# A change to a kernel

A Trainium2 kernel in raw Bass. Each change is traced through the code before it is run; then its result is given, and at the end why.

## The inputs

From the reference program:

~~~python
D_MODEL = 1024
BATCH = 1
SEQ = 512
DEPTH = 1
D_PLE = 256
RWKV_WIDTH = D_MODEL // 2
RWKV_HEAD = 64
RWKV_HEADS = RWKV_WIDTH // RWKV_HEAD
DECAY_LORA = 64
AAA_LORA = 64
GATE_LORA = 128
GN_EPS = RWKV_HEAD * 1e-5
DIFF_WIDTH = D_MODEL // 2
DIFF_HEADS = 4
DIFF_HEAD_DIM = DIFF_WIDTH // DIFF_HEADS // 2
SUBLN_EPS = 1e-5
Q_BLOCK = 128
D_FF = 4 * D_MODEL
NORM_EPS = 1e-6
RWKV_COLS = 3 * RWKV_WIDTH + DECAY_LORA + AAA_LORA + GATE_LORA
ATTN_COLS = 3 * DIFF_WIDTH
GATE_COLS = 2 * D_MODEL
IN_COLS = RWKV_COLS + ATTN_COLS + GATE_COLS
PLE_DIM = 256
EPS = 1e-6
GLA_HEADS = 4
GLA_DK = D_MODEL // 2 // GLA_HEADS
GLA_DV = D_MODEL // GLA_HEADS
GLA_RANK = 16
GLA_TAU = 16.0
GLA_CHUNK = 64
GLA_QK_W = GLA_HEADS * GLA_DK
GLA_V_W = GLA_HEADS * GLA_DV
ATT_GROUPS = ((128, 1), (512, 4), (2048, 16))
ATT_HEADS_PER_GROUP = 4
ATT_HEAD_DIM = 128
N_ATT_GROUPS = len(ATT_GROUPS)
N_ATT_HEADS = N_ATT_GROUPS * ATT_HEADS_PER_GROUP
ATT_W = ATT_HEADS_PER_GROUP * ATT_HEAD_DIM
def setup_inputs(seed=0):
    out = dict(first_inputs(seed))
    for name, value in second_inputs(seed + 1).items():
        if name != "x":
            out[name + "_2"] = value
    return out
def setup_inputs(seed=0):
    import zlib
    import numpy as np
    out = dict(_drawn_inputs(seed))
    spreads = {}
    factors = {'rwkv_w2': 8.0,
     'rwkv_a0': 3.804,
     'rwkv_a2': 4.272,
     'rwkv_k_k': 6.357,
     'rwkv_k_a': 3.326,
     'rwkv_lnx_w': 3.485,
     'rwkv_lnx_b': 8.0,
     'lam_k1': 2.745,
     'lam_k2': 4.305,
     'norm_ple_g': 7.851,
     'ln1_2': 4.016,
     'b_a_2': 3.345,
     'gla_gn_2': 22.068,
     'ln2_2': 12.078,
     'ln3_2': 200.0,
     'ln_f_2': 22.675,
     'p_2': 8.0,
     'w_pp_2': 8.0,
     'w_pg_2': 8.0,
     'rel_bias_2': 6.071}
    for name, (base, spread) in spreads.items():
        noise = np.random.default_rng([zlib.crc32(name.encode()), seed]).standard_normal(out[name].shape)
        drawn = base * np.exp(spread * noise) if base else spread * noise
        out[name] = jnp.asarray(drawn.astype(out[name].dtype))
    for name, factor in factors.items():
        out[name] = (out[name] * factor).astype(out[name].dtype)
    return out
~~~

## The kernel

This version passes the check below. Parts that the changes do not touch are left out, as marked.

~~~python
from contextlib import ExitStack
import numpy as np
import concourse.bass as bass
from concourse import mybir
ACT = mybir.ActivationFunctionType
ALU = mybir.AluOpType
AXX = mybir.AxisListType.X
F32 = mybir.dt.float32
F32R = mybir.dt.float32r
U32 = mybir.dt.uint32
S = 512
D = 1024
# ... lines 13 to 21 left out
P_CONST, P_SMALL, P_SCAN, P_LNW, P_ACC, P_SQ, P_RST, P_RST2, P_T = 0, 1, 2, 3, 4, 5, 6, 7, 8
# ... lines 23 to 33 left out
def constants():
# ... lines 35 to 46 left out
    c = dict(c_ident=np.eye(128), c_masks=np.stack([strict, incl]), c_causal=t[:, None] <= t[None, :], c_alibi=alibi, c_rel=rel)
# ... lines 48 to 62 left out
class Noted:
    def __init__(self, notes):
        self.notes = notes
    def then_inc(self, sem, n):
        self.notes.append(("inc", sem.name, n))
class Stream:
# ... lines 69 to 71 left out
    def wait_ge(self, *events):
        for sem, value in events:
            if self.e is None:
                self.notes.append(("wait", sem, value))
            elif value and self.met.get(sem.name, 0) < value:
                self.met[sem.name] = value
                self.e.wait_ge(sem, value)
    def put(self, ns, call, table=None):
        if self.e is None:
            self.notes.append(("op", ns, table))
            return Noted(self.notes)
        return call(self.e)
    def dma_start(self, out, in_):
        if self.e is None:
            self.notes.append(("dma", self.dma_ns, 4 * int(np.prod(in_.shape))))
            return Noted(self.notes)
        return self.e.dma_start(out, in_)
# ... lines 89 to 108 left out
class Vector(Stream):
# ... lines 110 to 130 left out
    def add_max(self, out, a, b, top):
        return self.put(self.ns(a), lambda e: e.tensor_tensor_reduce(out, a, b, 1.0, NEG, ALU.add, ALU.max, top))
# ... lines 133 to 136 left out
class Pool(Vector):
    base, rate, last = 100, 1 / 3.5, None
    def mark(self, s, *keys):
        up = s.up(*keys)
# ... lines 141 to 144 left out
    def dma_add(self, out, in_):
        if self.e is None:
            self.notes.append(("dma", self.dma_ns, 8 * int(np.prod(in_.shape))))
# ... lines 148 to 154 left out
    def up(self, *keys):
        self.n += 1
        self.k.note(keys, self.sem, self.n)
        return self.sem, 1
    def up16(self, *keys):
        self.n += 16
        self.k.note(keys, self.sem, self.n)
        return self.sem, 16
# ... lines 163 to 168 left out
class Kernel:
# ... lines 170 to 173 left out
        self.pe, self.dv, self.ac = Tensor(196, 60), Vector(140, 60), Scalar(142, 450)
        self.pl, self.sp = Pool(60, 1040), Stream(60, 450)
# ... lines 176 to 179 left out
        self.chunks, self.units, self.need, self.need_lo, self.bank, self.bank_after = [], [], {}, {}, {}, {}
# ... lines 181 to 188 left out
    def sig(self, name):
        if name not in self.sigs:
            self.sigs[name] = Sig(self, self.ctx.enter_context(self.nc.semaphore("s_" + name)))
        return self.sigs[name]
# ... lines 193 to 196 left out
    def at(self, *key):
        if self.rehearsing:
            return key, None
        return self.ev[key]
    def page(self, name, page, shape, dtype=F32, off=0):
        self.names += 1
        return self.nc.alloc_sbuf_tensor_at(f"{name}_{self.names}", shape, dtype, offset=BASE + PAGE * page + off)
    def m(self, name, page, shape, dtype=F32, off=0):
        return self.page(name, P_M + page, shape, dtype, off)
    def small(self, name, *shape):
        n = -(-int(np.prod(shape)) // 8) * 8
        page = 0 if self.smalls[0] + n <= 512 else 1
        t = self.page(name, (P_SMALL, P_END)[page], [128] + list(shape), F32, 4 * self.smalls[page])
        self.smalls[page] += n
        assert self.smalls[page] <= (512, 472)[page]
# ... lines 212 to 222 left out
    def fixed_tiles(self):
        self.ident = self.page("ident", P_CONST, [128, 128])
        self.mask2 = self.page("mask2", P_CONST, [128, 2, 128], off=512)
        self.strict, self.incl = self.mask2[:, 0, :], self.mask2[:, 1, :]
        self.causal = self.page("causal", P_CONST, [128, 128], off=512)
        self.ones = self.page("ones", P_CONST, [128, 128], off=1536)
        self.pvt = self.small("pvt", 112)
        self.scan = self.page("scan", P_SCAN, [128, 512])
        self.lnw = self.page("lnw", P_LNW, [128, 512])
        self.T = [self.page("T", P_T + i, [128, 512]) for i in range(3)]
        self.SQ, self.ACC2 = self.page("SQ", P_SQ, [128, 512]), self.page("ACC2", P_SQ, [128, 512])
        self.ACC = self.page("ACC", P_ACC, [128, 512])
        self.RST, self.RST2 = self.page("RST", P_RST, [128, 512]), self.page("RST2", P_RST2, [128, 512])
        self.SQ2 = self.page("SQ2", P_RST2, [128, 512])
        self.AH, self.AL = self.page("AH", P_SQ, [128, 512], F32R), self.page("AL", P_RST, [128, 512], F32R)
        self.XH, self.XL = self.page("XH", P_XH, [128, 8, 512], F32R), self.page("XL", P_XL, [128, 8, 512], F32R)
        self.XT = self.page("XT", P_XT, [128, 8, 512])
        self.raw = [self.page("raw", P_RAW + 4 * i, [128, 2048]) for i in range(NRAW)]
        self.wh = [self.page("wh", P_WH + 2 * i, [128, 1024], F32R) for i in range(NW)]
        self.wl = [self.page("wl", P_WL + 2 * i, [128, 1024], F32R) for i in range(NW)]
# ... lines 243 to 247 left out
    def chunk(self, w, k0, nk, c0, ncol):
        ci = len(self.chunks)
        raw = self.raw[ci % NRAW][:, 0:nk * ncol].rearrange("p (k n) -> p k n", k=nk)
        self.chunks.append(dict(w=w, k0=k0, nk=nk, c0=c0, ncol=ncol, raw=raw))
        return ci
    def unit(self, src, kk, nn, ready, ci=None, rows=False):
# ... lines 254 to 259 left out
        self.units.append(dict(i=ui, src=src, hi=hi, lo=lo, both=both, kk=kk, nn=nn, ready=ready))
# ... lines 261 to 276 left out
        sp = self.sp
# ... lines 278 to 288 left out
        ac = self.ac
# ... lines 290 to 299 left out
        dv = self.dv
# ... lines 301 to 312 left out
        self.bank[key] = self.ps[b]
# ... lines 314 to 320 left out
        pe, bank = self.pe, self.bank[key]
# ... lines 322 to 337 left out
        pe, bank = self.pe, self.bank[key]
# ... lines 339 to 408 left out
    def pe_dense(self, s):
# ... lines 410 to 419 left out
        self.ring, self.last_use[2] = (0, 1), [("mx", 3, 3, 1)]
# ... lines 421 to 600 left out
        sp, a = self.sp, self.a
# ... lines 602 to 620 left out
        sp, a = self.sp, self.a
# ... lines 622 to 630 left out
    def pe_begin(self, s):
# ... lines 632 to 648 left out
        yield from self.pe_spread(s, "rst0", self.T[2], self.ps[5], ("begin", 5))
# ... lines 650 to 653 left out
    def dv_begin(self, s):
        dv = self.dv
# ... lines 656 to 679 left out
        yield from self.dv_spread(s, "rst0", self.rs, self.T[2])
# ... lines 681 to 702 left out
    def ac_begin(self, s):
        ac, a = self.ac, self.a
# ... lines 705 to 713 left out
        yield from self.ac_spread(s, "rst0", self.RST, self.ps[5])
# ... lines 715 to 717 left out
    def pl_begin(self, s):
# ... lines 719 to 721 left out
        pl.power(self.rs[:, :], self.ms[:, :], self.mhalf[:, 0:4]).then_inc(*pl.mark(s, ("rs", "rst0")))
    def ac_x(self, s):
        ac = self.ac
# ... lines 725 to 729 left out
        dv = self.dv
# ... lines 731 to 742 left out
        ac = self.ac
# ... lines 744 to 747 left out
    def pl_keep(self, s):
        pl = self.pl
        for f in range(8):
            yield
            pl.wait_ge(self.at("begin", f), *([self.at("chunk", 2)] if f else []))
            pl.dma_start(self.scr_x[f], self.XT[:, f, :]).then_inc(*self.sig(f"spill{f}").up16(("scrx", f)))
    def dv_spread(self, s, name, vec, dg):
        dv = self.dv
# ... lines 756 to 761 left out
        pe.wait_ge(self.at("dg", name), self.at(*free))
        for j in range(4):
            i = pe.transpose(bank[:, 128 * j:128 * j + 128], dg[:, 128 * j:128 * j + 128], self.ident[:, :])
        i.then_inc(*s.up(("spT", name)))
    def ac_spread(self, s, name, out, bank, *free):
        ac = self.ac
        yield
        ac.wait_ge(self.at("spT", name), *[self.at(*f) for f in free])
        ac.copy(out[:, :], bank[:, :]).then_inc(*s.up((name,)))
    SEQ = [("rw", 0), ("rw", 1), ("av", 0), ("aqk", 0), ("ga", 0), ("ga", 1), ("aqk", 1), ("ga", 2), ("ga", 3)]
    RW = [12, 13, 0, 1, 4, 5, 8, 9, 2, 3, 6, 7, 10, 11]
    def block1_tiles(self):
        m, page, small, scratch = self.m, self.page, self.small, self.scratch
        self.AR = [m("AR", 2 * i, [128, 2, 512]) for i in range(4)]
        self.BT = [m("BT", 8 + i, [128, 512]) for i in range(4)]
        self.KT = [m("KT", 12 + i, [128, 512]) for i in range(4)]
        self.V = [m("V", 16 + i, [128, 512]) for i in range(4)]
        self.GD, self.WA = m("GD", 20, [128, 512]), m("WA", 25, [128, 512])
        self.ND, self.NO = m("ND", 21, [128, 32, 32]), m("NO", 23, [128, 32, 32])
        self.UC = m("UC", 21, [128, 32, 32])
        self.LW, self.G2 = page("LW", P_SQ, [128, 512]), page("G2", P_RST2, [128, 512])
        self.BON, self.WC = small("BON", 4, 4, 2), small("WC", 4, 8)
        self.kn, self.rn = small("kn", 2, 8), small("rn", 2, 8)
        self.LS = [m("LS", 42 + i, [128, 512], F32R) for i in range(2)]
        self.LD = [m("LD", 44 + i, [128, 512], F32R) for i in range(2)]
        self.LL = m("LL", 46, [128, 512], F32R)
        self.prep_pages = [[m("prep_pages", 26 + 5 * p + x, [128, 512]) for x in range(5)] for p in range(2)]
        self.prep_dg = [self.T[2], self.SQ]
        self.rw_dst = {12: self.WA[:, :], 13: self.GD[:, :]}
        for i in range(4):
            self.rw_dst.update({i: self.AR[i][:, 1, :], 4 + i: self.KT[i][:, :], 8 + i: self.V[i][:, :]})
        self.scr_n, self.scr_u = scratch("scr_n", (32, 4, 32, 32)), scratch("scr_u", (32, 4, 32, 32))
        self.IN, self.IU, self.IW = m("IN", 26, [128, 32, 32]), m("IU", 28, [128, 32, 32]), m("IW", 30, [128, 512])
        self.OAH = [m("OAH", 2 * i, [128, 512], F32R) for i in range(4)]
        self.OAL = [m("OAL", 8 + i, [128, 512], F32R) for i in range(4)]
        self.x["OA"] = [t[:, :] for t in self.OAH], [t[:, :] for t in self.OAL]
        self.W = []
        for p0, out in ((25, self.T[2]), (36, self.SQ)):
            pg = lambda name, n, shape: m(name, p0 + n, shape)
            b = dict(ARB=pg("ARB", 0, [128, 2, 2, 128]), AKR=pg("AKR", 1, [128, 2, 2, 2, 64]), BP=pg("BP", 2, [128, 2, 2, 128]), KP=pg("KP", 3, [128, 2, 2, 128]),
                     VT=pg("VT", 4, [128, 2, 128]), MP=m("MP", p0 + 4, [128, 4, 64], off=1024), X=pg("X", 5, [128, 4, 128]), G=pg("G", 6, [128, 4, 128]),
                     UA=pg("UA", 7, [128, 4, 128]), UB=pg("UB", 8, [128, 2, 2, 128]), NB=pg("NB", 9, [128, 2, 2, 128]), SB=pg("SB", 10, [128, 4, 128]), out=out)
            b["st"] = [small("gst", 4) for _ in range(3)]
            self.W.append(b)
        self.W[0].update(banks=(self.ps[4], self.ps[5]), todo=WORK[0], may=[("inv",), ("su",), ("bonc", 2), ("bonc", 3)])
        self.W[1].update(banks=(self.ps[6], self.ps[7]), todo=WORK[1], may=[("tot", 3, 3), ("l", "OB", 3)])
        self.AV = m("AV", 36, [128, 4, 512])
        self.AQ = [m("AQ", 40 + 2 * i, [128, 2, 512]) for i in range(2)]
        self.AP = [m("AP", 44 + i, [128, 512]) for i in range(4)]
# ... lines 811 to 817 stand in the diff
        self.items = [(h, b) for h in range(4) for b in range(4)]
        self.scr_ga, self.scr_mb = scratch("scr_ga", (8, 128, 512)), scratch("scr_mb", (8, 128, 512))
        self.GA, self.MB = m("GA", 28, [128, 8, 512]), m("MB", 36, [128, 8, 512])
        self.MH, self.ML = m("MH", 12, [128, 8, 512], F32R), m("ML", 20, [128, 8, 512], F32R)
        self.x["MG"] = [self.MH[:, k, :] for k in range(8)], [self.ML[:, k, :] for k in range(8)]
    def tile_uses(self):
        T, use = self.T, self.use
        c = 0
        for what, pr in self.SEQ:
            if what == "rw":
                for n in (self.RW[0:8], self.RW[8:])[pr]:
                    use(("rw", n), T[c % 2], ("col", n))
                    c += 1
            if what == "ga":
                for n in (2 * pr, 2 * pr + 1):
                    use(("ga", n), T[c % 2], ("gad", n))
                    c += 1
        self.last_use[self.AP[3].name], self.last_use[self.scan.name] = [("tot", 3, 3)], [("fb", 3), ("bonc", 2), ("bonc", 3)]
        for n in range(8):
            use(("gb", n), (T[0], T[1], self.AP[3], self.scan)[n % 4], ("mbd", n))
        self.last_use[T[2].name] = [("l", "OA", i) for i in range(4)]
        for n in range(1, 8):
            use(("wo", 0, n), T[n % 2], ("sqa", 0, n))
        self.mlp_uses(0)
        for n in range(8):
            use(("pg", n), T[n % 2], ("xp", n))
        for n in range(1, 8):
            use(("psq", n), T[2], ("sqp", n))
        for n in range(1, 8):
            use(("psq2", n), self.SQ2, ("sqp2", n))
        use(("spB",), T[2], ("spT", "rstB"))
        use(("spC",), T[2], ("spT", "rst2B"))
        for h in range(4):
            for hf in range(2):
                use(("gn", h, hf), T[(2 * h + hf) % 3], ("gfb", h, hf))
        for n in range(8):
            use(("hr", n), T[n % 3], ("l", "OG", n))
        c = 0
        for pr in range(4):
            for n in (2 * pr, 2 * pr + 1):
                use(("gg", n), T[c % 3], ("mb2d", n))
                c += 1
        for pr in range(4):
            for n in (2 * pr, 2 * pr + 1):
                use(("gt", n), T[c % 3], ("mgs", n))
                c += 1
        for n in range(1, 8):
            use(("wo", 1, n), T[n % 2], ("sqa", 1, n))
        self.mlp_uses(1)
# ... lines 867 to 880 left out
    def dv_out1(self, s):
        dv = self.dv
        for what, pr in self.SEQ:
            if what == "rw":
                for n in (self.RW[0:8], self.RW[8:])[pr]:
                    yield
                    dv.wait_ge(self.at("acc", "rw", n), self.at("rst0"), *self.freed("rw", n))
# ... lines 888 to 891 left out
            elif what == "aqk":
                for c in range(2):
                    for i in range(2):
                        h = 2 * pr + i
                        yield
                        dv.wait_ge(self.at("acc", "aqk", c, h), self.at("rst0"), self.at("za", 3))
# ... lines 898 to 928 left out
    def dv_gate(self, s, name, n):
        dv = self.dv
        yield
        rst = {"ga": "rst0", "gb": "rst0", "pg": "rst1", "gg": "rstB", "gt": "rstB", "hr": "rstB"}[name]
# ... lines 933 to 935 left out
        ac, g = self.ac, self.tile[name, n]
# ... lines 937 to 939 left out
    def ac_out1(self, s):
        ac = self.ac
        for what, pr in self.SEQ:
# ... lines 943 to 953 left out
            elif what == "av":
                for j in range(4):
                    yield
                    ac.wait_ge(self.at("acc", "av", j), self.at("rs", "rst0"), self.at("lam"))
# ... lines 958 to 972 left out
        dv = self.dv
# ... lines 974 to 995 left out
    def ac_lora(self, s):
        ac = self.ac
# ... lines 998 to 1010 left out
        ac.wait_ge(self.at("col", 13), *[self.at("scrx", f) for f in range(8)])
        ac.activation(self.GD[:, :], self.GD[:, :], ACT.Sigmoid).then_inc(*s.up(("gd",)))
    def dv_lora(self, s):
        dv = self.dv
# ... lines 1015 to 1023 left out
    def pe_prep(self, s, i):
        self.patient = PATIENCE[2]
        pe, bank = self.pe, self.ps[4 + i % 2]
        pb, cs = self.prep_pages[i % 2][1], slice(128 * i, 128 * i + 128)
        for x, (name, free) in enumerate((("zw", ("abe", i - 2, 1) if i >= 2 else ("pv",) if i == 0 else ("rst0",)), ("za", ("sg", i)))):
# ... lines 1029 to 1058 left out
        ac, bank = self.ac, self.ps[4 + i % 2]
# ... lines 1060 to 1090 left out
    def dv_prep(self, s, i):
        dv, bank, p = self.dv, self.ps[4 + i % 2], i % 2
# ... lines 1093 to 1105 left out
        dv.wait_ge(self.at("rn", i), self.at("ll"), self.at("spT", "rst0"))
# ... lines 1107 to 1149 left out
        sp = self.sp
# ... lines 1151 to 1162 left out
    def dv_inverse(self, s):
        dv, N, U, W = self.dv, self.IN, self.IU, self.IW
# ... lines 1165 to 1168 left out
        for st in range(31):
            yield
            j, n = st + 1, 31 - st
            w = W[:, 0:j * n].rearrange("p (j t) -> p j t", t=n)
            dv.wait_ge(s.now(), self.at("nin"))
            dv.tensor_tensor(w, bc(U[:, 0:j, st], 2, n), bc(N[:, st, st + 1:32], 1, j), ALU.mult).then_inc(*s.up())
            yield
            dv.wait_ge(s.now())
            dv.tensor_tensor(U[:, 0:j, st + 1:32], U[:, 0:j, st + 1:32], w, ALU.add).then_inc(*s.up(("inv",)))
    def halves_of(self, w):
        return [(i, hf) for i in self.W[w]["todo"] for hf in range(2)]
    def pe_worker(self, s, w):
        self.patient = 0
        pe, b, at = self.pe, self.W[w], self.at
# ... lines 1183 to 1185 left out
        for i, hf in self.halves_of(w):
# ... lines 1187 to 1190 left out
            for h, bank in enumerate((B0, B1)):
# ... lines 1192 to 1194 left out
                if last is None:
                    pe.wait_ge(*([at("abe", 2, 1), at("abe", 3, 1)] if w == 0 else [at("l", "OB", 3), at("mx", 3, 3, 1)]))
# ... lines 1197 to 1302 left out
        bank, yc = self.W[w]["banks"][1], self.W[w]["out"]
# ... lines 1304 to 1309 left out
        pl, b, at = self.pl, self.W[w], self.at
# ... lines 1311 to 1333 left out
        ac, b, at = self.ac, self.W[w], self.at
# ... lines 1335 to 1373 left out
    def dv_worker(self, s, w):
        dv, b, at = self.dv, self.W[w], self.at
# ... lines 1376 to 1379 left out
        for i, hf in self.halves_of(w):
# ... lines 1381 to 1409 left out
            else:
                dv.wait_ge(*([at("kb", 2), at("spT", "rst0")] if w == 0 else [at("kb", 3)]))
# ... lines 1412 to 1418 left out
    def dv_group_norm(self, s, w):
        dv, b, at = self.dv, self.W[w], self.at
        out, (st_s, st_v, st_r), bank = b["out"], b["st"], b["banks"][1]
# ... lines 1422 to 1441 left out
            dv.tensor_scalar(st_v[:, :], st_v[:, :], 1.0 / 64, ALU.mult, GN_EPS, ALU.add).then_inc(*s.up(("gms", *me)))
            yield
            dv.wait_ge(at("gr", *me))
            dv.tensor_tensor(heads(yc), heads(yc), bc(st_r[:, :], 2, 64), ALU.mult).then_inc(*s.up())
            yield
            dv.wait_ge(s.now(), at("lnw"))
            dv.tensor_tensor(pairs(yc), pairs(yc), bc(self.lnw[:, 128 * i:128 * i + 128], 1, 2), ALU.mult).then_inc(*s.up())
            yield
            dv.wait_ge(s.now())
            dv.tensor_tensor(yc, yc, bv, ALU.add).then_inc(*s.up(("yf", *me)))
            yield
            dv.wait_ge(at("yab", *me))
            dv.tensor_tensor(bv, bv, bank[:, 256:512], ALU.mult).then_inc(*s.up(("ya", *me)))
            yield
            dv.wait_ge(at("oah", *me))
            dv.tensor_tensor(self.OAL[i][:, hc], bv, self.OAH[i][:, hc].bitcast(F32), ALU.subtract).then_inc(*s.up(("gdone", *me), ("l", "OA", i)))
    def ac_group_norm(self, s, w):
        ac, b, at = self.ac, self.W[w], self.at
        bank, out = b["banks"][1], b["out"]
        yc, bv = out[:, 0:256], out[:, 256:512]
        for i, hf in self.halves_of(w):
            me = (i, hf)
            yield
            ac.wait_ge(at("gyc", *me))
            ac.activation(bank[:, 256:512], yc, ACT.Square).then_inc(*s.up(("gsq", *me)))
            yield
            ac.wait_ge(at("yt", *me))
            ac.activation(bv, bank[:, 0:256], ACT.Identity, bias=self.vec("rwkv_lnx_b", i)).then_inc(*s.up(("yab", *me)))
            yield
            ac.wait_ge(at("ya", *me))
            ac.copy(self.OAH[i][:, 256 * hf:256 * hf + 256], bv).then_inc(*s.up(("oah", *me), ("h", "OA", i)))
    def pl_group_norm(self, s, w):
        pl, st = self.pl, self.W[w]["st"]
        for i, hf in self.halves_of(w):
            yield
            pl.wait_ge(*pl.idle(), self.at("gms", i, hf))
            pl.power(st[2][:, :], st[1][:, :], self.mhalf[:, 0:4]).then_inc(*pl.mark(s, ("gr", i, hf)))
    SCORES_FROM = ("free", "av", 0)
    def attn_pages(self, h, b):
        first = 6 * h + (0, 1, 2, 4)[b]
        return [first, first + 1] if b >= 2 else [first]
    def attn_parts(self, h, b):
        n = 128 * (b + 1)
        pg = [self.AP[p % 4] for p in self.attn_pages(h, b)]
        return [pg[0][:, 0:n], pg[1][:, 0:n] if b >= 2 else pg[0][:, n:2 * n]]
    def page_end(self, p):
        h, q = p // 6, p % 6
        return ("pt", h, (0, 1, 2, 2, 3, 3)[q]) if q in (0, 1, 2, 4) else ("cmb", h, (2, 3)[q == 5])
    def sp_attn(self, s):
# ... lines 1491 to 1498 stand in the diff
        last = [("begin", 6), self.SCORES_FROM]
        for h, b in self.items:
            n = 128 * (b + 1)
            yield
            qk = self.AQ[h % 2]
            pe.wait_ge(self.at("free", "aqk", 1, h), self.at("free", "aqk", 0, h), *[self.at(*e) for e in last])
            for c in range(2):
                rows, bank = slice(64 * c, 64 * c + 64), self.ps[(6, 2)[c]]
                pe.matmul(bank[:, 0:n], qk[rows, 0, 128 * b:128 * b + 128], qk[rows, 1, 0:n], True, True).then_inc(*s.up(("sc", h, b, c)))
            last = [("mx", h, b, 0), ("mx", h, b, 1)]
    def dv_scores(self, s):
        dv = self.dv
        for x, (h, b) in enumerate(self.items):
            n, st, P = 128 * (b + 1), self.st[x % 4], self.attn_parts(h, b)
            for c in range(2):
                bank = self.ps[(6, 2)[c]]
                yield
# ... lines 1516 to 1522 stand in the diff
        ac = self.ac
        for x, (h, b) in enumerate(self.items):
            st, P = self.st[x % 4], self.attn_parts(h, b)
            for c in range(2):
                yield
                ac.wait_ge(self.at("nm", h, b, c))
                ac.activation(P[c], P[c], ACT.Exp, bias=st[:, 2 + c:3 + c], accum=st[:, 4 + c:5 + c]).then_inc(*s.up(("e", h, b)))
    def dv_sums(self, s):
        dv = self.dv
        for x, (h, b) in enumerate(self.items):
            st, P = self.st[x % 4], self.attn_parts(h, b)
            yield
            dv.wait_ge(self.at("e", h, b), self.at("lam"))
            dv.reciprocal(st[:, 6:8], st[:, 4:6]).then_inc(*s.up())
            dv.wait_ge(s.now())
            dv.tensor_scalar(st[:, 7:8], st[:, 7:8], self.nlam[:, :], ALU.mult).then_inc(*s.up())
            dv.wait_ge(s.now())
            dv.tensor_scalar(P[1], P[1], st[:, 7:8], ALU.mult).then_inc(*s.up())
            dv.wait_ge(s.now())
            dv.scalar_tensor_tensor(P[0], P[0], st[:, 6:7], P[1], ALU.mult, ALU.add).then_inc(*s.up(("cmb", h, b)))
    def pe_sums(self, s):
        pe, at, bank, ob = self.pe, self.at, self.ps[7], self.ps[3]
        self.patient = PATIENCE[0]
        free = [("begin", 7)]
        for x in range(17):
            if x < 16:
                h, b = self.items[x]
                P = self.attn_parts(h, b)[0]
                yield
                pe.wait_ge(at("cmb", h, b), *[at(*e) for e in free])
                for k in range(b + 1):
                    t = pe.transpose(bank[:, 128 * k:128 * k + 128], P[:, 128 * k:128 * k + 128], self.ident[:, :])
                t.then_inc(*s.up(("pt", h, b)))
                free = [("pte", h, b)]
            if x:
                h, b = self.items[x - 1]
                pt = self.PT[(x - 1) % 2]
                yield
                pe.wait_ge(at("pte", h, b), *[at("free", "av", j) for j in range(4)])
                if b == 0 and h:
                    pe.wait_ge(at("obn", h - 1))
                for k in range(b + 1):
                    t = pe.matmul(ob[:, 128 * b:128 * b + 128], pt[:, 128 * k:128 * k + 128], self.AV[:, k, 128 * h:128 * h + 128], k == 0 and b == 0, k == b)
                t.then_inc(*s.up(("tot", h, b)))
                if b == 0 and h:
                    yield from self.pe_attn_norm(s, h - 1, free)
                    free = [("l", "OB", h - 1)]
        yield from self.pe_attn_norm(s, 3, free)
    def pe_attn_norm(self, s, h, free):
        pe, bank = self.pe, self.ps[7]
        yield
        pe.wait_ge(self.at("obn", h), *[self.at(*e) for e in free])
        for b in range(4):
            t = pe.transpose(bank[:, 128 * b:128 * b + 128], self.scan[:, 128 * b:128 * b + 128], self.ident[:, :])
        t.then_inc(*s.up(("fb", h)))
    def ac_sums(self, s):
        ac, bank = self.ac, self.ps[7]
        for x, (h, b) in enumerate(self.items):
            n, pt = 128 * (b + 1), self.PT[x % 2]
            yield
            ac.wait_ge(self.at("pt", h, b), *([self.at("tot", *self.items[x - 2])] if x >= 2 else [self.at("scrx", f) for f in range(8)]))
            ac.copy(pt[:, 0:n], bank[:, 0:n]).then_inc(*s.up(("pte", h, b)))
    def ac_attn_norm(self, s):
        ac, sq, ob = self.ac, self.scan, self.ps[3]
        for h in range(4):
            yield
            ac.wait_ge(self.at("tot", h, 3), *([self.at("fb", h - 1)] if h else [self.at(x, i) for x in ("cs", "a") for i in range(4)]))
            ac.activation(sq[:, :], ob[:, :], ACT.Square).then_inc(*s.up(("asq", h)))
            yield
# ... lines 1592 to 1597 stand in the diff
        four = lambda t: t[:, :].rearrange("p (b d) -> p b d", b=4)
        for h in range(4):
            ms, rs = self.o4[h % 2]
            yield
            dv.wait_ge(self.at("asq", h))
            dv.row_sum(ms[:, :], four(sq)).then_inc(*s.up())
            yield
            dv.wait_ge(s.now())
            dv.tensor_scalar(ms[:, :], ms[:, :], 1.0 / 128, ALU.mult, 1e-5, ALU.add).then_inc(*s.up(("ams", h)))
            yield
            dv.wait_ge(self.at("ars", h))
            dv.tensor_tensor(four(sq), four(ob), bc(rs[:, :], 2, 128), ALU.mult).then_inc(*s.up(("obn", h)))
            yield
            dv.wait_ge(self.at("h", "OB", h))
            dv.scalar_tensor_tensor(self.OBL[:, h, :], self.ps[7][:, :], self.sg[:, :], self.OBH[:, h, :].bitcast(F32),
                                    ALU.mult, ALU.subtract).then_inc(*s.up(("l", "OB", h)))
    def pl_attn_norm(self, s):
        pl = self.pl
        for h in range(4):
            ms, rs = self.o4[h % 2]
            yield
            pl.wait_ge(*pl.idle(), self.at("ams", h))
            pl.power(rs[:, :], ms[:, :], self.mhalf[:, 0:4]).then_inc(*pl.mark(s, ("ars", h)))
    def plan_block1(self):
        a, plan = self.a, self.plan
        w = a["w_in"][0]
        plan("rw", w, 0, 8, 1536, 256, "k", 2)
        for name, n in self.SEQ:
            if name == "rw":
                for c in (0, 512, 1024):
                    plan("rw", w, 0, 8, c + 256 * n, 256, "n", 2)
            elif name == "ga":
                plan("ga", w, 0, 8, 3328 + 256 * n, 256, "n", 2)
            elif name == "aqk":
                for c in (0, 512):
                    plan("aqk", w, 0, 8, 1792 + c + 256 * n, 256, "n", 2)
            else:
                for k0 in (0, 4):
                    plan("av", w, k0, 4, 1792 + 1024, 512, "k", 2)
        plan("gb", w, 0, 8, 4352, 256, "n", 2)
        for pr in range(4):
            if pr < 3:
                plan("gb", w, 0, 8, 4352 + 256 * (pr + 1), 256, "n", 2)
            plan("pb", a["w_proj_b"][0], 0, 4, 256 * pr, 256, "n", 1)
        for pr in range(2):
            plan("pa", a["w_proj_a"][0], 0, 4, 512 * pr, 512, "n", 2)
        for pr in range(4):
            plan("wo", a["w_out"][0], 0, 8, 256 * pr, 256, "n", 2)
        self.plan_ff(0, a["w_ff1"][0], a["w_ple"][0])
        for pr in range(4):
            plan("pg", a["w_ple_gate"][0], 0, 8, 256 * pr, 256, "n", 2)
    def plan_ff(self, blk, w1, wp):
# ... lines 1650 to 1652 left out
        def product(g, i):
            q, kind, k = made[i]
            us = [self.unit(self.RB[g][q][:, 2 * h:2 * h + 2, :], 2, 512, ("rb", blk, g, q) if kind == "rb" else ("ts", blk, g, k, h)) for h in range(2)]
            self.f2_units.setdefault((blk, g), []).append(us)
# ... lines 1657 to 1669 left out
        sp = self.sp
# ... lines 1671 to 1674 left out
    def sp_load1(self, s):
        sp = self.sp
# ... lines 1677 to 1682 left out
        for n in (0, 2, 4, 6):
            yield
            sp.wait_ge(self.at("scrx", n), self.at("scrx", n + 1), self.at("acc", "pb", 7))
# ... lines 1686 to 1694 left out
        dv = self.dv
# ... lines 1696 to 1700 left out
        ac = self.ac
# ... lines 1702 to 1706 left out
        dv = self.dv
# ... lines 1708 to 1717 left out
        ac = self.ac
# ... lines 1719 to 1726 left out
        dv = self.dv
# ... lines 1728 to 1734 left out
    def mlp_tiles(self):
# ... lines 1736 to 1743 left out
        self.E = self.page("E", P_SCAN, [128, 4, 256])
# ... lines 1745 to 1748 left out
        self.PPH = [self.page("PPH", p, [128, 512], F32R) for p in (P_SQ, P_RST)]
        self.PPL = [self.page("PPL", p, [128, 512], F32R) for p in (P_RST2, P_T + 2)]
        for n in ("PP0", "PP1"):
            self.x[n] = [t[:, :] for t in self.PPH], [t[:, :] for t in self.PPL]
        self.PLT = self.page("PLT", P_XL, [128, 8, 512])
        self.prows = self.page("prows", P_SCAN, [128, 4, 256])
# ... lines 1755 to 1776 left out
        ac = self.ac
# ... lines 1778 to 1785 left out
        dv, at = self.dv, self.at
# ... lines 1787 to 1819 left out
        pl, at = self.pl, self.at
# ... lines 1821 to 1830 left out
        sp, at = self.sp, self.at
# ... lines 1832 to 1841 left out
        dv = self.dv
# ... lines 1843 to 1857 left out
        ac = self.ac
# ... lines 1859 to 1870 left out
        ac = self.ac
# ... lines 1872 to 1895 left out
        dv = self.dv
# ... lines 1897 to 1906 left out
        ac = self.ac
# ... lines 1908 to 1916 left out
        dv = self.dv
# ... lines 1918 to 1927 left out
        ac = self.ac
# ... lines 1929 to 1935 left out
        ac = self.ac
# ... lines 1937 to 1942 left out
        dv = self.dv
# ... lines 1944 to 1957 left out
        ac = self.ac
# ... lines 1959 to 1963 left out
        dv = self.dv
# ... lines 1965 to 1984 left out
        ac = self.ac
# ... lines 1986 to 1998 left out
        dv = self.dv
# ... lines 2000 to 2029 left out
        dv = self.dv
# ... lines 2031 to 2094 left out
    def block2_tiles(self):
        m, page, small, scratch = self.m, self.page, self.small, self.scratch
# ... lines 2097 to 2102 left out
        self.BI = [page("BI", P_ACC, [128, 4, 256]), page("BI", P_LNW, [128, 4, 128]), page("BI", P_RST2, [128, 4, 128])]
# ... lines 2104 to 2108 left out
        self.GP = [[m("GP", 28 + i, [128, 512]) for i in range(3)], [m("GP", 35, [128, 512]), m("GP", 36, [128, 512]), page("GP", P_LNW, [128, 512])]]
# ... lines 2110 to 2116 left out
        self.P = [m("P", 41, [128, 4, 896]), m("P", 48, [128, 4, 512]), m("P", 52, [128, 4, 512])]
# ... lines 2118 to 2134 left out
        self.lnf = page("lnf", P_SCAN, [128, 1024])
# ... lines 2136 to 2200 left out
        dv = self.dv
# ... lines 2202 to 2219 left out
        for g, (w, after) in enumerate(((256, ("m2",)), (128, ("gq", 3)), (128, ("x2", 7)))):
# ... lines 2221 to 2226 left out
        sp = self.sp
# ... lines 2228 to 2250 left out
        ac = self.ac
# ... lines 2252 to 2256 left out
        dv = self.dv
# ... lines 2258 to 2261 left out
        dv, at = self.dv, self.at
        yield
        bank = self.bank[("ha",)]
# ... lines 2265 to 2309 left out
        ac, at = self.ac, self.at
# ... lines 2311 to 2333 left out
        dv, at = self.dv, self.at
# ... lines 2335 to 2345 left out
        ac, at = self.ac, self.at
# ... lines 2347 to 2355 left out
        dv, at = self.dv, self.at
# ... lines 2357 to 2365 left out
        sp = self.sp
# ... lines 2367 to 2391 left out
        ac, at = self.ac, self.at
# ... lines 2393 to 2413 left out
        dv, at = self.dv, self.at
# ... lines 2415 to 2438 left out
        pe, at, bank = self.pe, self.at, self.gla_bank
# ... lines 2440 to 2480 left out
        ac, at = self.ac, self.at
# ... lines 2482 to 2491 left out
        dv, at = self.dv, self.at
# ... lines 2493 to 2504 left out
    def ac_gla_norm(self, s):
        ac, at = self.ac, self.at
        for h in range(4):
            for hf in range(2):
                x, sq, ob = 2 * h + hf, self.tile["gn", h, hf], self.gla_bank["ob", h, hf]
                st = self.gst[x % 4]
# ... lines 2511 to 2514 left out
                for p in range(2):
                    ac.activation(sq[:, 256 * p:256 * p + 256], ob[:, 256 * p:256 * p + 256], ACT.Square, accum=st[:, p:p + 1]).then_inc(*s.up(("gsq2", h, hf)))
# ... lines 2517 to 2520 left out
        ac = self.ac
# ... lines 2522 to 2524 left out
    def dv_gla_norm(self, s):
        dv, at = self.dv, self.at
        for h in range(4):
            for hf in range(2):
                x, sq, ob = 2 * h + hf, self.tile["gn", h, hf], self.gla_bank["ob", h, hf]
                st = self.gst[x % 4]
                yield
                dv.wait_ge(at("gsq2", h, hf))
                dv.tensor_scalar(st[:, 0:2], st[:, 0:2], 1.0 / 256, ALU.mult, 1e-6, ALU.add).then_inc(*s.up(("gms2", h, hf)))
                yield
                dv.wait_ge(at("gr2", h, hf))
                dv.tensor_tensor(sq[:, :].rearrange("p (j d) -> p j d", j=2), ob[:, :].rearrange("p (j d) -> p j d", j=2),
                                 bc(st[:, 2:4], 2, 256), ALU.mult).then_inc(*s.up(("gob", h, hf)))
    def pl_gla_norm(self, s):
        pl = self.pl
        for h in range(4):
            for hf in range(2):
                st = self.gst[(2 * h + hf) % 4]
                yield
                pl.wait_ge(*pl.idle(), self.at("gms2", h, hf))
                pl.power(st[:, 2:4], st[:, 0:2], self.mhalf[:, 0:2]).then_inc(*pl.mark(s, ("gr2", h, hf)))
# ... lines 2546 to 2550 left out
        pe, at = self.pe, self.at
# ... lines 2552 to 2563 left out
    def dv_dil_scores(self, s):
        dv, at = self.dv, self.at
        for g in range(3):
            P, ST = self.P[g], self.ST[g]
            for h in range(4):
                x, o = 4 * g + h, 0
                for j, ((k0, n), (part, off)) in enumerate(zip(BLOCKS[g], self.dil_parts(g))):
# ... lines 2571 to 2573 left out
                    dv.add_max(P[:, h, o:o + n], bk[:, off:off + n], bi, ST[:, j, h, 0:1]).then_inc(*s.up(("dmx", g, h)))
# ... lines 2575 to 2581 left out
        st = [self.canon, self.ST[1], self.ST[2]]
        yield
        dv.wait_ge(at("canon"), at("dex", 2, 3), s.now())
        dv.tensor_tensor(M[:, :, :], st[0][:, :, :, 0], st[1][:, :, :, 0], ALU.max).then_inc(*s.up())
        dv.wait_ge(s.now())
        dv.tensor_tensor(M[:, :, :], M[:, :, :], st[2][:, :, :, 0], ALU.max).then_inc(*s.up())
        dv.wait_ge(s.now())
        for g in range(3):
            dv.tensor_tensor(E[:, g, :, :], st[g][:, :, :, 0], M[:, :, :], ALU.subtract).then_inc(*s.up(("dE",)))
        yield
        dv.wait_ge(at("dEx"))
        dv.tensor_tensor(dn[:, :, :], E[:, 0, :, :], st[0][:, :, :, 1], ALU.mult).then_inc(*s.up())
        for g in (1, 2):
            dv.wait_ge(s.now())
            dv.tensor_tensor(tm[:, :, :], E[:, g, :, :], st[g][:, :, :, 1], ALU.mult).then_inc(*s.up())
# ... lines 2597 to 2603 left out
    def ac_dil_scores(self, s):
        ac, at = self.ac, self.at
        for g in range(3):
            P, ST = self.P[g], self.ST[g]
            for h in range(4):
                o = 0
                for j, (k0, n) in enumerate(BLOCKS[g]):
                    yield
                    ac.wait_ge(at("dnm", g, h))
                    ac.activation(P[:, h, o:o + n], P[:, h, o:o + n], ACT.Exp, bias=self.NM[(4 * g + h) % 2][:, j:j + 1],
# ... lines 2614 to 2619 left out
        pl, at = self.pl, self.at
# ... lines 2621 to 2633 left out
    def dil_items(self, h):
        items = []
        for g in range(3):
            o = 0
            for j, (k0, n) in enumerate(BLOCKS[g]):
                for x in range(n // 128):
                    items.append((g, j, (k0 // 128 + x) if g == 0 else j, self.P[g][:, h, o + 128 * x:o + 128 * x + 128]))
                o += n
        return items
    def dv_dil_sum(self, s):
        dv, at = self.dv, self.at
        for h in range(4):
            for g in (1, 2, 0):
                o = 0
                for j, (k0, n) in enumerate(BLOCKS[g]):
                    yield
                    w = self.P[g][:, h, o:o + n]
# ... lines 2651 to 2657 left out
        pe, at = self.pe, self.at
# ... lines 2659 to 2677 left out
        ac, at = self.ac, self.at
# ... lines 2679 to 2700 left out
        ac = self.ac
# ... lines 2702 to 2714 left out
        ac = self.ac
# ... lines 2716 to 2722 left out
        dv, at = self.dv, self.at
# ... lines 2724 to 2735 left out
        ac = self.ac
# ... lines 2737 to 2742 left out
        ac = self.ac
# ... lines 2744 to 2749 left out
        dv, at = self.dv, self.at
# ... lines 2751 to 2768 left out
        ac = self.ac
# ... lines 2770 to 2783 left out
        sp = self.sp
# ... lines 2785 to 2833 left out
        yield "operands", None, self.ac_operands
    def pool_lanes(self):
        a = self.a
        yield "norms", 0, self.pl_norms
        yield "a", 0, lambda s: self.chain(self.pl_prep(s, 0), self.pl_prep(s, 2))
        yield "b", 0, lambda s: self.chain(self.pl_prep(s, 1), self.pl_prep(s, 3))
        yield "wa", 1000, lambda s: self.pl_worker(s, 0)
        yield "wb", 1000, lambda s: self.pl_worker(s, 1)
        yield "gna", 0, lambda s: self.pl_group_norm(s, 0)
        yield "gnb", 0, lambda s: self.pl_group_norm(s, 1)
        yield "onorm", 0, lambda s: self.chain(self.pl_attn_norm(s), self.pl_gla_norm(s), self.pl_last(s))
        yield "tsum", 0, self.pl_weight_sums
        yield "merge", 500, lambda s: self.chain(self.pl_merge(s), self.pl_blank2(s))
        yield "spill", 8000, lambda s: self.chain(self.pl_params(s), self.pl_keep(s), self.pl_ple(s, 0, a["p"][0, 0]), self.pl_rel_bias(s), self.pl_copy_bias(s), self.pl_spill2(s), self.pl_load_bias(s),
                                                  self.pl_dil(s), self.pl_ple(s, 1, a["p_2"][0, 0]), self.pl_lnf(s))
    def sync_lanes(self):
        yield "x", -10, self.sp_begin
        yield "params", 500, lambda s: self.chain(self.sp_params(s), self.sp_inverse(s))
        yield "attn", 0, lambda s: self.chain(self.sp_attn(s), self.sp_block2(s), self.sp_last(s))
        yield "spill", 1000, lambda s: self.chain(self.sp_spill1(s), self.sp_merge2(s))
        yield "load", 1000, self.sp_load1
        yield "w", 100, self.sp_w
        yield "second", 100, self.sp_second
    @staticmethod
    def chain(*parts):
        for part in parts:
            yield from part
            yield
    def rehearse(self):
        for eng, stream, lanes in (("pe", self.pe, self.tensor_lanes), ("dv", self.dv, self.vector_lanes), ("ac", self.ac, self.scalar_lanes),
                                   ("pl", self.pl, self.pool_lanes), ("sp", self.sp, self.sync_lanes)):
            self.order[eng] = []
            for name, slack, write in lanes():
                self.splitting = self.patient = self.late = 0
                lane = Lane(eng, name, write, slack)
                sig, gen = self.sig(f"{eng}_{name}"), None
                gen, more = write(sig), True
                while more:
                    stream.notes = []
                    try:
                        next(gen)
                    except StopIteration:
                        more = False
                    lane.steps.append(stream.notes)
                    lane.unit_of.append(self.splitting)
                    lane.patience.append(self.patient)
                    lane.late.append(self.late)
                self.lanes.append(lane)
        self.rehearsing = False
        for sig in self.sigs.values():
            sig.n = 0
    def arrange(self):
        streams = dict(pe=self.pe, dv=self.dv, ac=self.ac, pl=self.pl, sp=self.sp)
        when, count, clock, table, dma_end, dense = {}, {}, dict.fromkeys(streams, 0.0), "?", dict.fromkeys(streams, 0.0), 0
        place = {key: (sem.name, value) for key, (sem, value) in self.ev.items()}
        ready = {}
        def moment(sem, value):
            for v, t in when[sem]:
                if v >= value:
                    return t
        def can_go(lane):
            if lane in ready:
                return ready[lane]
            t, own = 0.0, {n[1] for n in lane.steps[lane.i] if n[0] == "inc"}
            for note in lane.steps[lane.i]:
                if note[0] == "wait":
                    sem, value = place[note[1]] if note[2] is None else (note[1].name, note[2])
                    if count.get(sem, 0) >= value:
                        t = max(t, moment(sem, value) if value else 0.0)
                    elif sem not in own:
                        return None
            ready[lane] = t = t + lane.late[lane.i]
            return t
        left = {eng: [l for l in self.lanes if l.stream == eng] for eng in streams}
        while any(left.values()):
            best = None
            for eng, lanes in left.items():
                go = [(can_go(l), l) for l in lanes]
                go = [x for x in go if x[0] is not None]
                if go:
                    start = max(clock[eng], min(t for t, _ in go))
                    if best is None or start < best[0]:
                        best = start, eng, [x for x in go if x[0] <= start]
            assert best is not None, "lanes wait for each other: " + str([(l.stream, l.name, l.i, l.steps[l.i][:6]) for ls in left.values() for l in ls])
            start, eng, go = best
            def due(x):
                t, l = x
                if eng == "pe":
                    return l.slack
                if l.slack is None:
                    need, lead = {("dv", "lo"): (self.need_lo, 2500), ("ac", "hi"): (self.need, 5000), ("ac", "operands"): (self.s_need, 5000),
                                  ("dv", "operands"): (self.s_need, 3500)}[eng, l.name]
                    return max(t, clock["pe"]) + 227 * (need[l.unit_of[l.i]] - dense) - lead
                return t + l.slack
            lane = min(go, key=due)[1]
            if eng == "pe":
                was = self.order[eng][-1] if self.order[eng] else lane
                dense_lane = [l for _, l in go if l.name == "dense"]
                if was.name == "dense" and dense_lane and all(start - t < l.patience[l.i] for t, l in go if l.name != "dense"):
                    lane = dense_lane[0]
            now, stream = start, streams[eng]
            if eng == "pe" and (lane.name == "dense") != (was.name == "dense"):
                now += 90
            for note in lane.steps[lane.i]:
                if note[0] == "wait":
                    sem, value = place[note[1]] if note[2] is None else (note[1].name, note[2])
                    if value:
                        now = max(now, moment(sem, value))
                elif note[0] == "op":
                    now += note[1]
                    end = now + stream.tail
                    if lane.name == "dense":
                        dense += 1
                    if note[2] in TABLES and table not in TABLES[note[2]]:
                        table = TABLES[note[2]][0]
                        now += 1300
                elif note[0] == "dma":
                    now += note[1]
                    end = dma_end[eng] = max(dma_end[eng], now + 1300) + note[2] / 290.0
                    end += 500
                else:
                    count[note[1]] = count.get(note[1], 0) + note[2]
                    when.setdefault(note[1], []).append((count[note[1]], end))
            clock[eng] = now
            self.order[eng].append(lane)
            ready.pop(lane, None)
            lane.i += 1
            if lane.i == len(lane.steps):
                left[eng].remove(lane)
        self.estimate = clock
    def write(self, eng, stream, e):
        stream.e, stream.met = e, {}
        self.pl.last = None
        for lane in self.order[eng]:
            if lane.gen is None:
                lane.gen = lane.write(self.sig(f"{eng}_{lane.name}"))
            next(lane.gen, None)
def build(nc, a, out):
    with ExitStack() as ctx:
        k = Kernel(nc, ctx, a, out)
        k.rehearse()
        k.arrange()
        with nc.Block() as block:
            @block.tensor
            def _(e):
                k.write("pe", k.pe, e)
            @block.vector
            def _(e):
                k.write("dv", k.dv, e)
            @block.scalar
            def _(e):
                k.write("ac", k.ac, e)
            @block.gpsimd
            def _(e):
                k.write("pl", k.pl, e)
            @block.sync
            def _(e):
                k.write("sp", k.sp, e)
_INS = [
    "x", "p", "norm_mix_g", "w_in", "rwkv_mu", "rwkv_w0", "rwkv_w2", "rwkv_a0", "rwkv_a2", "rwkv_g2", "rwkv_k_k", "rwkv_k_a", "rwkv_r_k", "rwkv_lnx_w", "rwkv_lnx_b", "lam_q1", "lam_k1", "lam_q2", "lam_k2", "diff_subln_g", "w_proj_a", "w_proj_b", "w_out", "norm_mlp_g", "w_ff1", "w_ff2", "norm_ple_g", "w_ple", "w_ple_gate", "final_norm_g", "p_2", "ln1_2", "w_in_2", "w_a2_2", "b_a_2", "gla_gn_2", "w_o_gla_2", "w_o_attn_2", "w_out_2", "ln2_2", "w_mlp1_2", "w_mlp2_2", "ln3_2", "w_pp_2", "w_pg_2", "rel_bias_2", "ln_f_2",
]
def kernel(**inputs):
    import numpy as _np
    import concourse.bacc as _bacc
    from concourse import mybir as _mybir
    from concourse.bass_utils import run_bass_kernel_spmd as _run
    nc = _bacc.Bacc("TRN2", target_bir_lowering=False, num_devices=1)
    arrays, aps = {}, {}
    given = {name: _np.ascontiguousarray(inputs[name]) for name in _INS}
    for name, a in {**given, **constants()}.items():
        arrays[f"in_{name}_dram"] = a
        aps[name] = nc.dram_tensor(f"in_{name}_dram", a.shape, _mybir.dt.from_np(a.dtype), kind="ExternalInput").ap()
    out = nc.dram_tensor("out_0_dram", (1, S, D), F32, kind="ExternalOutput").ap()
    build(nc, aps, out)
    r = _run(nc, [arrays], core_ids=[0])
    return r.results[0]["out_0_dram"]
~~~

## The check

Each version is built for the chip and then run in the instruction-level simulator with its race detector on. The run must end, and the outputs must be finite and agree with the reference within bounds. A version can fail by a data race, a semaphore race, a deadlock, NaN or inf, wrong values, a read of memory that it has not written, or a refusal by the build. The simulator fills memory that was never written with NaN and refuses most reads of bytes that still belong to an earlier tile.

## Change 1, to the kernel above

~~~diff
--- before.py
+++ after.py
@@ -811,7 +811,7 @@
         self.OBH, self.OBL = m("OBH", 48, [128, 4, 512], F32R), m("OBL", 52, [128, 4, 512], F32R)
         self.x["OB"] = [self.OBH[:, k, :] for k in range(4)], [self.OBL[:, k, :] for k in range(4)]
         self.PT = [m("PT", 51, [128, 512]), m("PT", 55, [128, 512])]
-        self.ALB = page("ALB", P_ACC, [128, 512])
+        self.ALB = [page("ALB", P_ACC, [128, 512]), m("ALB", 50, [128, 512])]
         self.st = [small("st", 8) for _ in range(4)]
         o4 = small("o4", 4, 4)
         self.o4 = [(o4[:, i, :], o4[:, 2 + i, :]) for i in range(2)]
@@ -1491,8 +1491,8 @@
         sp = self.sp
         for h in range(4):
             yield
-            sp.wait_ge(self.at("mx", h - 1, 3, 1) if h else self.at("rst0"))
-            sp.dma_start(self.ALB[:, :], self.a["c_alibi"][h]).then_inc(*self.sig("alb").up16(("alb", h)))
+            sp.wait_ge(*([self.at("mx", h - 2, 3, 1)] if h >= 2 else [self.at("rst0")] if h == 0 else [self.at("scrx", f) for f in range(8)]))
+            sp.dma_start(self.ALB[h % 2][:, :], self.a["c_alibi"][h]).then_inc(*self.sig(f"alb{h % 2}").up16(("alb", h)))
     def pe_scores(self, s):
         pe = self.pe
         self.patient = PATIENCE[0]
@@ -1516,7 +1516,7 @@
                 dv.wait_ge(self.at("sc", h, b, c), self.at("alb", h), *[self.at(*self.page_end(p - 4)) for p in self.attn_pages(h, b) if p >= 4])
                 if x >= 4:
                     dv.wait_ge(self.at("cmb", *self.items[x - 4]))
-                dv.add_max(P[c], bank[:, 0:n], self.ALB[:, 384 - 128 * b:512], st[:, c:c + 1]).then_inc(*s.up(("mx", h, b, c)))
+                dv.add_max(P[c], bank[:, 0:n], self.ALB[h % 2][:, 384 - 128 * b:512], st[:, c:c + 1]).then_inc(*s.up(("mx", h, b, c)))
                 dv.wait_ge(s.now())
                 dv.tensor_scalar(st[:, 2 + c:3 + c], st[:, c:c + 1], -1.0, ALU.mult).then_inc(*s.up(("nm", h, b, c)))
     def ac_scores(self, s):
@@ -1592,6 +1592,8 @@
             ac.wait_ge(self.at("fb", h), self.at("lam"), *[self.at("scrx", f) for f in range(8)])
             if h == 3:
                 ac.wait_ge(self.at("tot", 3, 3))
+            if h == 2:
+                ac.wait_ge(self.at("mx", 3, 3, 1))
             ac.copy(self.OBH[:, h, :], self.ps[7][:, :], self.sg[:, :]).then_inc(*s.up(("h", "OB", h)))
     def dv_attn_norm(self, s):
         dv, sq, ob = self.dv, self.scan, self.ps[3]
~~~

### Trace

1. The hunks in order.
 - `self.ALB` becomes a list: the old `P_ACC` page, and a new [128, 512] fp32 tile at m page 50.
 - `sp_attn` loads into `ALB[h % 2]`. Its waits are `rst0` (h=0), all `scrx` (h=1) and `mx(h-2,3,1)` (h=2, 3). Its semaphores are `alb0` and `alb1`.
 - `dv_scores` reads `ALB[h % 2]`.
 - `ac_attn_norm` adds a wait on `("mx", 3, 3, 1)` before the h=2 copy into `OBH`.

2. Placement. One [128, 512] fp32 tile is 2048 bytes per partition. `OBH` starts at 48 with four such rows, so page 50 is exactly `OBH[:, 2, :]`. `PT` takes 51 and 55, `OBL` 52 to 55, `AP` 44 to 47, `AQ` 40 to 43, and the second worker ends at 46. Inside block 1 the only later printed owner of page 50 is `OBH[:, 2, :]`. The bytes were already in use, so no space is added.

3. Semaphores by hand. h=0 raises `alb0` to 16, h=1 raises `alb1` to 16, h=2 raises `alb0` to 32, h=3 raises `alb1` to 32. Can loads 0 and 2 mix in one count? Load 2 is issued after `mx(0,3,1)`, which itself waited for `alb0` 16. Load 3 follows `mx(1,3,1)`, which waited for `alb1` 16. Loads 0 and 1 may be in flight together, but on separate semaphores. The Trainium skill's DMA page asks for one semaphore per in-flight slot, and this meets it. `up16` resets after rehearsal through `self.sigs`, which contains both names.

4. Reuse of each table. Load 2 overwrites table 0, whose last reader is `add_max` of (0,3), c=1, the event waited for. Load 3 does the same after (1,3), c=1. The reads use `h % 2`: (0,0) takes columns 384:512 of table 0, (1,0) takes 384:512 of table 1, and (3,3) takes 0:512 of table 1. Each waits for `alb(h)`. The widths stay n, and SBUF beside a PSUM bank is legal as before.

5. End of table 1. Who writes page 50 after `mx(3,3,1)`? `OBH[:, 2, :]` is written only by the h=2 copy, now behind that event. The h=0, 1 and 3 copies land on 48, 49 and 51. `OBL` row 2 lands on page 54. No printed overlap is left.

6. Does the new wait close a cycle? `h OB 2` gates `l OB 2`, which gates the next transposes in `pe_sums`. At x=13 the lane first transposes item (3,1), then does total (3,0), then the norm of head 2. Then `free` becomes `l OB 2`, so `pt(3,2)` is held until `mx(3,3,1)`.
 Item (3,3) uses pages 22 and 23, whose `page_end(18)` and `page_end(19)` are `pt(3,0)` and `pt(3,1)`. Both precede the hold. It also needs `cmb(2,3)`. Item (3,2) uses pages 20 and 21, needing `pt(2,3)` and `cmb(2,3)`; item (3,1) uses 19, needing `cmb(2,2)`. Scores need the preceding `mx` and `aqk` frees. Nothing needs `pt(3,2)` or `l OB 2`, so no cycle appears. `arrange` also places the engine orders along one satisfiable sequence.

7. Start of table 1. What held page 50 earlier? `PT` on 51 and 55 and `OBH` wait for all `scrx`, which points to `XT` beneath. The new load waits for all eight spills, so the spill reads and the `begin` writes are ordered. Other readers of `XT`, such as those making `XH` and `XL`, stand in left-out lines. The old first overwrite came after scores, hence after those operands; the printed lines do not show that for `scrx` alone.
 The same lane issued h=0 first, behind `rst0`. That chain passes through Vector's spread of `rs`, after all eight slices. An operand read of an early slice is normally ordered on Vector before it. The deciding lines are left out; the printed ones give no failure.

8. Does the h=1 load hang? `pl_keep` needs `begin` and chunk 2 only, neither depending on attention. The SP wait is met in the arranged order.

9. Forecast: a pass. The riskiest new access is the h=1 write to page 50, covered by the `scrx` waits and the preceding `rst0` wait, with some doubt about unseen `XT` readers. A race there is the main alternative; the other end is closed by `ac.wait_ge(self.at("mx", 3, 3, 1))`.

Verdict before the run: it passes the check (chance of passing: 77 in 100).

### Result

The version passed the check. It also gave the right result on a Trainium2 chip.

## Why change 1 passed

A near version read memory that it had not written, or went out of bounds:

~~~text
RuntimeError: Attempt to read data for sbuf tensor ALB_145_193 (id: 150) accessed memory that's potentially conflicting with
  - OBH_140_188 (line 203, 
~~~

From that version to this one:

~~~diff
--- before.py
+++ after.py
@@ -1593,4 +1593,6 @@
             if h == 3:
                 ac.wait_ge(self.at("tot", 3, 3))
+            if h == 2:
+                ac.wait_ge(self.at("mx", 3, 3, 1))
             ac.copy(self.OBH[:, h, :], self.ps[7][:, :], self.sg[:, :]).then_inc(*s.up(("h", "OB", h)))
     def dv_attn_norm(self, s):
@@ -2884,5 +2886,4 @@
             sig.n = 0
     def arrange(self):
-        self.tr = []
         streams = dict(pe=self.pe, dv=self.dv, ac=self.ac, pl=self.pl, sp=self.sp)
         when, count, clock, table, dma_end, dense = {}, {}, dict.fromkeys(streams, 0.0), "?", dict.fromkeys(streams, 0.0), 0
@@ -2956,5 +2957,4 @@
                     count[note[1]] = count.get(note[1], 0) + note[2]
                     when.setdefault(note[1], []).append((count[note[1]], end))
-            self.tr.append((eng, lane.name, lane.i, clock[eng], start, now))
             clock[eng] = now
             self.order[eng].append(lane)
~~~

The new second table is `m("ALB", 50, [128, 512])`, the same bytes as `OBH[:, 2, :]`. The last readers of `ALB[1]` are the head-3 `add_max` calls, and the writer of those bytes is the Scalar copy for h == 2. That copy otherwise waits for `fb(2)`, `lam` and the spills.

`fb(2)` follows `pt(3,1)` and `tot(3,0)` on the Tensor queue, and the `add_max` calls for (3,3) need `pt(3,1)`. So nothing else printed puts `mx(3,3,1)` before the copy. `ac.wait_ge(self.at("mx", 3, 3, 1))` does.

The near version lacked only this wait, apart from its trace-list lines. Its message names a read of an `ALB` tensor conflicting with `OBH`: likely a head-3 table read after the h == 2 copy had claimed page 50. The rule comes from the message and the check: most reads, under the old tile, of bytes taken over by another tile are refused.

The wait makes no cycle: the page waits of (3,3) are `pt(3,0)` and `pt(3,1)`, both before the Tensor lane first waits for `("l", "OB", 2)`. At the front, the `scrx` waits guard the h == 1 load. The two tables have separate semaphores, as the Trainium skill's DMA page asks of slots in flight.

The trace in hindsight. The forecast was right. Step 5 decided it, by naming the h == 2 copy as the next writer of page 50 and the new wait as its order; step 6 then showed that the wait makes no cycle on the printed path.

Step 6 is false in "Nothing needs `pt(3,2)` or `l OB 2`": the transpose for (3,2) waits for `("l", "OB", 2)`, and `pte(3,2)` waits for `pt(3,2)`. Only the path to `mx(3,3,1)` needs neither.

Step 7 rested on left-out lines for the `XT` readers and for the chain behind `rst0`. The passing run showed no race there in its simulated schedule, which settles that doubt for the check.

To carry over. When a second buffer is placed on bytes that a later tile owns in part, find the exact slice and make its first writer wait for the last read of the borrowed buffer. Then check that this read does not itself depend on that write.
